# Pre-norm sum of squares of norms 2, 4 and 6 moved to GpSimd with a two-matmul statistic, plus a packed mask table, three opening MLP tiles and a changed scale split

A Trainium2 kernel in raw Bass, reviewed for correctness before it was run.

## The reference

~~~python
import jax, jax.numpy as jnp
from jax import lax
import numpy as np
D_MODEL = 1024
BATCH = 1
SEQ = 512
DEPTH = 2
HEAD_DIM = 64
FOX_HEADS = 16
SWA_Q_HEADS = 16
SWA_KV_HEADS = 2
SWA_GROUP = SWA_Q_HEADS // SWA_KV_HEADS
WINDOW = 128
BLOCK = 128
D_FF = 4 * D_MODEL
ROPE_THETA = 10000.0
NORM_EPS = 1e-6
N_MIXERS = 2
N_FOX = (DEPTH + 1) // 2
N_SWA = DEPTH // 2
FOX_IN = 3 * FOX_HEADS * HEAD_DIM + FOX_HEADS
SWA_IN = (SWA_Q_HEADS + 2 * SWA_KV_HEADS) * HEAD_DIM
kernel_name = "fox_swa_sink_hybrid_sandwich"
def rms_norm(x, g):
    xf = x.astype(jnp.float32)
    y = xf * lax.rsqrt(jnp.mean(xf * xf, axis=-1, keepdims=True) + NORM_EPS)
    return (y * g.astype(jnp.float32)).astype(x.dtype)
def rope(x, positions):
    half = HEAD_DIM // 2
    inv_freq = 1.0 / (ROPE_THETA ** (jnp.arange(0, HEAD_DIM, 2, dtype=jnp.float32) / HEAD_DIM))
    ang = positions.astype(jnp.float32)[..., None] * inv_freq
    cos = jnp.cos(ang)[:, :, None, :].astype(x.dtype)
    sin = jnp.sin(ang)[:, :, None, :].astype(x.dtype)
    x1, x2 = x[..., :half], x[..., half:]
    return jnp.concatenate([x1 * cos - x2 * sin, x2 * cos + x1 * sin], axis=-1)
def fox_attention(h, w_in, b_f, w_out):
    B, S, _ = h.shape
    nb = S // BLOCK
    hd_all = FOX_HEADS * HEAD_DIM
    proj = h @ w_in
    scale = HEAD_DIM ** -0.5
    q = proj[..., :hd_all].reshape(B, S, FOX_HEADS, HEAD_DIM) * scale
    k = proj[..., hd_all:2 * hd_all].reshape(B, S, FOX_HEADS, HEAD_DIM)
    v = proj[..., 2 * hd_all:3 * hd_all].reshape(B, S, FOX_HEADS, HEAD_DIM)
    log_f = jax.nn.log_sigmoid((proj[..., 3 * hd_all:] + b_f).astype(jnp.float32))
    c = jnp.cumsum(log_f, axis=1).transpose(0, 2, 1)
    qb = q.transpose(0, 2, 1, 3).reshape(B, FOX_HEADS, nb, BLOCK, HEAD_DIM).transpose(2, 0, 1, 3, 4)
    cq = c.reshape(B, FOX_HEADS, nb, BLOCK).transpose(2, 0, 1, 3)
    kt = k.transpose(0, 2, 1, 3)
    vt = v.transpose(0, 2, 1, 3)
    key_pos = jnp.arange(S)
    def query_block(args):
        q_blk, c_blk, i = args
        s = jnp.einsum('bhqd,bhkd->bhqk', q_blk, kt, preferred_element_type=jnp.float32)
        s = s + c_blk[..., None] - c[:, :, None, :]
        q_pos = i * BLOCK + jnp.arange(BLOCK)
        s = jnp.where(key_pos[None, :] <= q_pos[:, None], s, -jnp.inf)
        p = jax.nn.softmax(s, axis=-1).astype(vt.dtype)
        return jnp.einsum('bhqk,bhkd->bhqd', p, vt)
    o = lax.map(query_block, (qb, cq, jnp.arange(nb)))
    o = o.transpose(1, 0, 3, 2, 4).reshape(B, S, hd_all)
    return o @ w_out
def swa_sink_attention(h, positions, w_in, sinks, w_out):
    B, S, _ = h.shape
    nb = S // BLOCK
    qd = SWA_Q_HEADS * HEAD_DIM
    kvd = SWA_KV_HEADS * HEAD_DIM
    proj = h @ w_in
    scale = HEAD_DIM ** -0.5
    q = rope(proj[..., :qd].reshape(B, S, SWA_Q_HEADS, HEAD_DIM), positions) * scale
    k = rope(proj[..., qd:qd + kvd].reshape(B, S, SWA_KV_HEADS, HEAD_DIM), positions)
    v = proj[..., qd + kvd:].reshape(B, S, SWA_KV_HEADS, HEAD_DIM)
    q = q.reshape(B, nb, BLOCK, SWA_KV_HEADS, SWA_GROUP, HEAD_DIM)
    k = k.reshape(B, nb, BLOCK, SWA_KV_HEADS, HEAD_DIM)
    v = v.reshape(B, nb, BLOCK, SWA_KV_HEADS, HEAD_DIM)
    def band(t):
        prev = jnp.pad(t, ((0, 0), (1, 0), (0, 0), (0, 0), (0, 0)))[:, :-1]
        return jnp.concatenate([prev, t], axis=2)
    kb, vb = band(k), band(v)
    s = jnp.einsum('bnqhgd,bnshd->bhgnqs', q, kb, preferred_element_type=jnp.float32)
    qi = jnp.arange(BLOCK)[:, None]
    kj = jnp.arange(2 * BLOCK)[None, :]
    diff = qi + BLOCK - kj
    in_window = (diff >= 0) & (diff < WINDOW)
    key_exists = (jnp.arange(nb)[:, None, None] > 0) | (kj >= BLOCK)[None]
    mask = in_window[None] & key_exists
    s = jnp.where(mask, s, -jnp.inf)
    sink = sinks.astype(jnp.float32).reshape(SWA_KV_HEADS, SWA_GROUP)[None, :, :, None, None, None]
    m = jnp.maximum(jnp.max(s, axis=-1, keepdims=True), sink)
    e = jnp.exp(s - m)
    denom = jnp.sum(e, axis=-1, keepdims=True) + jnp.exp(sink - m)
    p = (e / denom).astype(vb.dtype)
    o = jnp.einsum('bhgnqs,bnshd->bnqhgd', p, vb).reshape(B, S, qd)
    return o @ w_out
def squared_relu_mlp(h, w_up, w_down):
    return jnp.square(jax.nn.relu(h @ w_up)) @ w_down
def setup_inputs(seed: int = 0) -> dict:
    key = jax.random.key(seed)
    ks = jax.random.split(key, 14)
    f32 = jnp.float32
    nrm = lambda k, shape, s: jax.random.normal(k, shape, f32) * s
    return {
        "x": nrm(ks[0], (BATCH, SEQ, D_MODEL), 1.0),
        "positions": jnp.broadcast_to(jnp.arange(SEQ, dtype=jnp.int32)[None, :], (BATCH, SEQ)),
        "fox_w_in": nrm(ks[1], (N_FOX, D_MODEL, FOX_IN), D_MODEL ** -0.5),
        "fox_b_f": 3.0 + nrm(ks[2], (N_FOX, FOX_HEADS), 1.0),
        "fox_w_out": nrm(ks[3], (N_FOX, FOX_HEADS * HEAD_DIM, D_MODEL), (FOX_HEADS * HEAD_DIM) ** -0.5),
        "swa_w_in": nrm(ks[4], (N_SWA, D_MODEL, SWA_IN), D_MODEL ** -0.5),
        "swa_sinks": nrm(ks[5], (N_SWA, SWA_Q_HEADS), 0.5),
        "swa_w_out": nrm(ks[6], (N_SWA, SWA_Q_HEADS * HEAD_DIM, D_MODEL), (SWA_Q_HEADS * HEAD_DIM) ** -0.5),
        "norm_pre_mix": 1.0 + nrm(ks[7], (DEPTH, D_MODEL), 0.02),
        "norm_post_mix": 1.0 + nrm(ks[8], (DEPTH, D_MODEL), 0.02),
        "norm_pre_ffn": 1.0 + nrm(ks[9], (DEPTH, D_MODEL), 0.02),
        "norm_post_ffn": 1.0 + nrm(ks[10], (DEPTH, D_MODEL), 0.02),
        "mlp_w_up": nrm(ks[11], (DEPTH, D_MODEL, D_FF), D_MODEL ** -0.5),
        "mlp_w_down": nrm(ks[12], (DEPTH, D_FF, D_MODEL), D_FF ** -0.5),
    }
def reference(x, positions, fox_w_in, fox_b_f, fox_w_out, swa_w_in, swa_sinks, swa_w_out,
              norm_pre_mix, norm_post_mix, norm_pre_ffn, norm_post_ffn, mlp_w_up, mlp_w_down):
    for i in range(DEPTH):
        j = i // N_MIXERS
        h = rms_norm(x, norm_pre_mix[i])
        if i % N_MIXERS == 0:
            h = fox_attention(h, fox_w_in[j], fox_b_f[j], fox_w_out[j])
        else:
            h = swa_sink_attention(h, positions, swa_w_in[j], swa_sinks[j], swa_w_out[j])
        x = x + rms_norm(h, norm_post_mix[i])
        h = rms_norm(x, norm_pre_ffn[i])
        h = squared_relu_mlp(h, mlp_w_up[i], mlp_w_down[i])
        x = x + rms_norm(h, norm_post_ffn[i])
    return x
_drawn_inputs = setup_inputs
def setup_inputs(seed=0):
    import zlib
    import numpy as np
    out = dict(_drawn_inputs(seed))
    spreads = {}
    factors = {'swa_sinks': 7.165, 'norm_post_mix': 3.006, 'norm_pre_ffn': 3.299, 'norm_post_ffn': 10.1}
    for name, (base, spread) in spreads.items():
        noise = np.random.default_rng([zlib.crc32(name.encode()), seed]).standard_normal(out[name].shape)
        drawn = base * np.exp(spread * noise) if base else spread * noise
        out[name] = __import__('jax').numpy.asarray(drawn.astype(out[name].dtype))
    for name, factor in factors.items():
        out[name] = (out[name] * factor).astype(out[name].dtype)
    return out
~~~

## The kernel before

This version passed the check below.

Parts that the change does not touch are left out, as marked.

~~~python
from contextlib import ExitStack
import numpy as np
import concourse.bass as bass
from concourse import mybir
F32 = mybir.dt.float32
F32R = mybir.dt.float32r
I32 = mybir.dt.int32
ALU = mybir.AluOpType
ACT = mybir.ActivationFunctionType
AX_X = mybir.AxisListType.X
P = 128
SEQ = 512
D = 1024
D_FF = 4096
HD = 64
HEADS = 16
KV_HEADS = 2
GROUP = HEADS // KV_HEADS
NB = SEQ // P
KT = D // P
PAIRS = HEADS // 2
QD = HEADS * HD
KVD = KV_HEADS * HD
FOX_IN = 3 * QD + HEADS
EPS = 1e-6
SCALE = HD ** -0.5
NEG = -1e30
ROPE_THETA = 10000.0
RING = 4
RAW = 2
FIRST_SPLITS = (3, 6)
AHEAD = RING - 1
F_CHUNK = 16
CHUNKS = D_FF // P // F_CHUNK
HALVES = F_CHUNK // KT
W_FOX = 0
W_FOX_OUT = W_FOX + 1 + 3 * PAIRS
W_MLP = [W_FOX_OUT + KT, 0]
MLP_TILES = CHUNKS * (F_CHUNK + KT * HALVES)
W_SWA = W_MLP[0] + MLP_TILES
W_SWA_OUT = W_SWA + 2 + PAIRS
W_MLP[1] = W_SWA_OUT + KT
W_END = W_MLP[1] + MLP_TILES
G_FOX = 0
G_FOX_OUT = G_FOX + 1 + 3 * PAIRS
G_MLP = [G_FOX_OUT + KT, 0]
MLP_GROUPS = CHUNKS * (F_CHUNK + KT)
G_SWA = G_MLP[0] + MLP_GROUPS
G_SWA_OUT = G_SWA + 2 + PAIRS
G_MLP[1] = G_SWA_OUT + KT
EARLY = 6
TABLE_SLOT = HEADS - 1
FOX_OFF = [0, 128, 384, 768]
FOX_PT = [0, 512, 896, 1152]
FOX_P = 1280
SWA_P = NB * 2 * P
DIRECT = 2
DVE_SCALES = 2
def inv_freq():
    return np.float32(1) / (ROPE_THETA ** (np.arange(0, HD, 2) / HD)).astype(np.float32)
def two_pi_parts():
    rest, parts = 2 * np.pi, []
    for _ in range(5):
        step = 2.0 ** (np.floor(np.log2(rest)) - 5)
        parts.append(float(np.floor(rest / step) * step))
        rest -= parts[-1]
    return parts + [float(np.float32(rest))]
def trunk(nc, x, positions, fox_w_in, fox_b_f, fox_w_out, swa_w_in, swa_sinks, swa_w_out,
          norm_pre_mix, norm_post_mix, norm_pre_ffn, norm_post_ffn, mlp_w_up, mlp_w_down, out):
    with ExitStack() as ctx:
        def sb(name, shape, dt=F32):
            return ctx.enter_context(nc.sbuf_tensor(name, shape, dt))
        def sem(name):
            return ctx.enter_context(nc.semaphore(name))
        xT = sb("xT", [P, KT, SEQ])
        yT = sb("yT", [P, KT, SEQ])
        h_hi = sb("h_hi", [P, KT, SEQ], F32R)
        h_lo = sb("h_lo", [P, KT, SEQ], F32R)
        w_raw = sb("w_raw", [P, RAW, KT, P])
        w_hi = sb("w_hi", [P, RING, KT, P], F32R)
        w_lo = sb("w_lo", [P, RING, KT, P], F32R)
        act = sb("act", [P, 32, SEQ], F32R)
        pt_hi = sb("pt_hi", [P, FOX_P], F32R)
        pt_lo = sb("pt_lo", [P, FOX_P], F32R)
        v_hi = sb("v_hi", [P, 2, NB, P], F32R)
        v_lo = sb("v_lo", [P, 2, NB, P], F32R)
        tmp = sb("tmp", [P, 4, SEQ])
        rstd = sb("rstd", [P, SEQ])
        cos_t = sb("cos_t", [P, SEQ])
        sin_t = sb("sin_t", [P, SEQ])
        ident = sb("ident", [P, P])
        ones = sb("ones", [P, P])
        ident_r = sb("ident_r", [P, P], F32R)
        masks = sb("masks", [P, 2, 4 * P], F32R)
        gains = sb("gains", [P, 4, 2, KT])
        freq_row = sb("freq_row", [1, P])
        freq = sb("freq", [P, 1])
        sign = sb("sign", [P, 1])
        eps = sb("eps", [P, 1])
        b_f = sb("b_f", [P, 1])
        sinks = sb("sinks", [P, HEADS])
        nsinks = sb("nsinks", [P, HEADS])
        pool_flag = sb("pool_flag", [P, 1])
# ... lines 104 to 107 left out
        o_hi, o_lo = act[:, 0:8, :], act[:, 8:16, :]
        u_hi, u_lo = act[:, 0:F_CHUNK, :], act[:, F_CHUNK:2 * F_CHUNK, :]
        y_flat = yT[:, :, :].rearrange("p k t -> p (k t)")
        prob = [y_flat[:, h * FOX_P:(h + 1) * FOX_P] for h in range(2)]
        swa_prob = [y_flat[:, h * SWA_P:(h + 1) * SWA_P] for h in range(2)]
        rope = [y_flat[:, (5 + i) * SEQ:(6 + i) * SEQ] for i in range(3)]
        unrotated = [tmp[:, 1, :], tmp[:, 2, :]]
        swapped = [rope[0], tmp[:, 3, :]]
        x_in = y_flat.rearrange("p (b d) -> p b d", b=NB)
        mask_src = xT[:, KT - 2:KT, :]
        def fox_ops(p, side):
            s = 16 + 8 * (p % 2) + 4 * side
            return act[:, s, :], act[:, s + 1, :], act[:, s + 2, :], act[:, s + 3, :]
        def swa_q(p, side):
            s = 16 + 3 * (p % 2)
            return act[:, s + side, :], act[:, s + 2, :]
        def swa_q_low(p):
            return act[:, 22 + p % 2, :]
        k_rotated = y_flat[:, 2 * SWA_P:2 * SWA_P + SEQ]
        def swa_k(kv, side):
            return act[:, 24 + kv, :], act[:, 26 + 2 * kv + side, :]
        def fox_scaled(p):
            return (tmp[:, 1, :], tmp[:, 2, :]) if p else (y_flat[:, 0:SEQ], y_flat[:, SEQ:2 * SEQ])
        def half(side):
            return slice(HD * side, HD * side + HD)
        def bank(name):
            return ctx.enter_context(nc.psum_tensor(name, [P, SEQ], F32))
# ... lines 135 to 140 left out
        c_dram = nc.dram_tensor("c_scratch", (HEADS, 2, SEQ), F32R).ap()
# ... lines 142 to 152 left out
        const_done = sem("const_done")
        mask_done = sem("mask_done")
        freq_t = sem("freq_t")
        freq_done = sem("freq_done")
        angle_done = sem("angle_done")
        table_done = sem("table_done")
        xt_ready = sem("xt_ready")
        x_done = sem("x_done")
        sq_done = sem("sq_done")
        stat_done = sem("stat_done")
        ssq_done = sem("ssq_done")
        eps_set = sem("eps_set")
        r0_step = sem("r0_step")
        rstd_done = sem("rstd_done")
        hh_done = sem("hh_done")
        h_done = sem("h_done")
        yn_done = sem("yn_done")
        dve_step = sem("dve_step")
        squared = sem("squared")
        uhi_done = sem("uhi_done")
# ... lines 173 to 206 left out
        def group_bank(g):
            for base in G_MLP:
                if base <= g < base + MLP_GROUPS:
                    return mlp_acc[(g - base) % len(mlp_acc)]
            return acc[g % 2]
        def groups_before(g, looped):
            if looped:
                return g + 1 - len(mlp_acc)
            for base in G_MLP:
                if base <= g < base + MLP_GROUPS:
                    return max(base, g + 1 - len(mlp_acc))
            return g - 1
        def stats_before(norm):
            return norm // 2 * (KT + 2) + norm % 2 * KT
        block = ctx.enter_context(nc.Block())
        def fox_t(hd, i):
            return 7 * (hd // 2) + 1 + 3 * (hd % 2) + i
        FOX_S, FOX_T = HEADS * NB, PAIRS * 7
        SWA_T0 = FOX_T + 1
        @block.sync
        def _(sp):
            xr = x.rearrange("a (b p) d -> p (a b) d", p=P)
            for b in range(NB):
# ... lines 230 to 272 left out
        def _(pool):
            step = [0]
            def done(ins):
                step[0] += 1
                ins.then_inc(pool_step, 1)
                pool.wait_ge(pool_step, step[0])
            done(nc.gpsimd.memset(ident[:, :], 0.0))
            done(nc.gpsimd.affine_select(out=ident[:, :], in_=ident[:, :], compare_op=ALU.not_equal, fill=1.0,
                                         base=0, pattern=[[-1, P]], channel_multiplier=1))
            done(nc.gpsimd.memset(b_f[:, :], 0.0))
            nc.gpsimd.memset(ones[:, :], 1.0).then_inc(ident_done, 1)
            pool.wait_ge(ident_done, 1)
            for i, f in enumerate(inv_freq()):
                last = nc.gpsimd.memset(freq_row[0:1, :].rearrange("a (q i) -> a q i", i=HD // 2)[:, :, i], float(f))
            done(last)
            done(nc.gpsimd.memset(sign[:, :], 1.0))
            done(nc.gpsimd.memset(sign[0:32, :], -1.0))
            done(nc.gpsimd.memset(sign[64:96, :], -1.0))
            done(nc.gpsimd.memset(mask_src, 0.0))
            done(nc.gpsimd.memset(mask_src[:, 0, 0:P], NEG))
            for a, at, causal in ((0, 1, 1), (0, 2, 0), (0, 3, 1), (1, 0, 0), (1, 1, 1), (1, 2, 0), (1, 3, 1)):
                m = mask_src[:, a, at * P:(at + 1) * P]
                sgn = 1 if causal else -1
                done(nc.gpsimd.affine_select(out=m, in_=m, compare_op=ALU.is_ge if causal else ALU.is_gt, fill=NEG,
                                             base=0, pattern=[[-sgn, P]], channel_multiplier=sgn))
            nc.gpsimd.memset(pool_flag[:, :], 0.0).then_inc(const_done, 1)
            pool.wait_ge(const_done, 1)
            pool.wait_ge(xt_ready, KT)
            pool.dma_start(rope[2].bitcast(I32), positions.broadcast_to([P, SEQ])).then_inc(pos_landed, 16)
            for p in range(2):
                for side in range(2):
                    _, q2, _, k2 = fox_ops(p, side)
                    o = HD * (1 - side)
                    done(nc.gpsimd.memset(q2[half(1 - side), :].bitcast(F32), 0.0))
                    done(nc.gpsimd.memset(k2[half(1 - side), :].bitcast(F32), 0.0))
                    done(nc.gpsimd.memset(q2[o:o + 4, :].bitcast(F32), -1.0))
                    done(nc.gpsimd.memset(k2[o:o + 4, :].bitcast(F32), 1.0))
            pool.wait_ge(c_done, 1)
            pool.dma_start(c_dram[:, 0, :], pt_hi[P - HEADS:P, 0:SEQ]).then_inc(c_stored, 16)
            pool.dma_start(c_dram[:, 1, :], pt_lo[P - HEADS:P, 0:SEQ]).then_inc(c_stored, 16)
            pool.wait_ge(c_stored, 32)
            for p in range(PAIRS):
                if p >= 2:
                    pool.wait_ge(s_ready, 2 * NB * (p - 1))
                for side in range(2):
                    _, q2, _, k2 = fox_ops(p, side)
                    o = HD * (1 - side)
                    landed = aug_landed[p % 2] if p else aug0_landed[side]
                    pool.dma_start(q2[o:o + 2, :], c_dram[2 * p + side]).then_inc(landed, 16)
                    pool.dma_start(k2[o + 2:o + 4, :], c_dram[2 * p + side]).then_inc(landed, 16)
                if p == 0:
                    continue
                pool.wait_ge(hi_done, 2 * p + 1)
                for side in range(2):
                    q1, q2, _, _ = fox_ops(p, side)
                    pool.dma_start(q2[half(side), :], q1[half(side), :]).then_inc(aug_landed[p % 2], 16)
                pool.wait_ge(hi_done, 2 * p + 2)
                for side in range(2):
                    k1 = fox_ops(p, side)[2]
                    pool.dma_start(k1[half(1 - side), :], k1[half(side), :]).then_inc(aug_landed[p % 2], 16)
            pool.wait_ge(used, W_SWA)
            for kv in range(KV_HEADS):
                for side in range(2):
                    done(nc.gpsimd.memset(swa_k(kv, side)[1][half(1 - side), :].bitcast(F32), 0.0))
            nc.gpsimd.memset(pool_flag[:, :], 0.0).then_inc(aug_set, 1)
            def swap(i):
                pool.wait_ge(rot_done, i + 1)
                pool.wait_ge(rope_done, i - 1)
                for q in range(4):
                    pool.dma_start(swapped[i % 2][32 * (q ^ 1):32 * (q ^ 1) + 32, :],
                                   unrotated[i % 2][32 * q:32 * q + 32, :]).then_inc(swap_landed[i % 2], 16)
            def copy_q(p):
                pool.wait_ge(hi_done, 2 * PAIRS + 3 + p)
                for side in range(2):
                    q1, q2 = swa_q(p, side)
                    pool.dma_start(q1[half(side), :], q2[half(side), :]).then_inc(q_copied[p % 2], 16)
                pool.wait_ge(q_done, 2 + p)
                for side in range(2):
                    pool.dma_start(swa_q(p, side)[0][half(1 - side), :],
                                   swa_q_low(p)[half(side), :]).then_inc(q_copied[p % 2], 16)
            for p in range(DIRECT, PAIRS):
                swap(1 + p)
                copy_q(p)
        @block.tensor
        def _(pe):
            def project(n, g, rhs_hi, rhs_lo, k0=0, k1=KT, first=True, last=True, rhs_ready=None, starts=True,
                        looped=False, rw=0, rg=0):
                if k0 == 0 and starts:
                    pe.wait_ge(wlo_done, n + 1 + rw)
                    if first and g >= 2:
                        pe.wait_ge(acc_free, groups_before(g, looped) + rg)
                s, a = n % RING, group_bank(g)
                for k in range(k0, k1):
                    if rhs_ready:
                        rhs_ready(k)
                    nc.tensor.matmul(a[:, :], w_hi[:, s, k, :], rhs_hi(k), start=first and k == 0, stop=False)
                    nc.tensor.matmul(a[:, :], w_hi[:, s, k, :], rhs_lo(k), start=False, stop=False)
                    mm = nc.tensor.matmul(a[:, :], w_lo[:, s, k, :], rhs_hi(k), start=False,
                                          stop=last and k == KT - 1)
                return mm
            def finish(mm):
                mm.then_inc(used, 1)
            def of(t):
                return lambda k: t[:, k, :]
            def stat(norm, k):
                pe.wait_ge(sq_done, norm * KT + k + 1)
                nc.tensor.matmul(mix[norm % 2][:, :], ones[:, :], tmp[:, k % 2, :], start=(k == 0),
                                 stop=(k == KT - 1)).then_inc(stat_done, 1)
            def post_stat(norm):
                pe.wait_ge(ssq_done, (norm // 2 + 1) * (KT - 2))
                nc.tensor.matmul(mix[norm % 2][:, :], ones[:, :], rstd[:, :], start=True,
                                 stop=False).then_inc(stat_done, 1)
                pe.wait_ge(sq_done, (norm + 1) * KT)
                nc.tensor.matmul(mix[norm % 2][:, :], ones[:, :], tmp[:, (KT - 1) % 2, :], start=False,
                                 stop=True).then_inc(stat_done, 1)
            pe.wait_ge(ident_done, 1)
            for b in range(NB):
                pe.wait_ge(x_landed[b], 16)
                for k in range(KT):
                    mm = nc.tensor.transpose(x_banks[k][:, b * P:(b + 1) * P], x_in[:, b, k * P:(k + 1) * P],
                                             ident[:, :])
                    if b == NB - 1:
                        mm.then_inc(xt_ready, 1)
            def first_tiles(n, g, norm, count):
                for k in range(KT):
                    stat(norm, k)
                    pe.wait_ge(h_done, norm // 2 * KT + k + 1)
                    for i in range(count):
                        if k == 0:
                            pe.wait_ge(wlo_done, n + i + 1)
                        mm = project(n + i, g + i, of(h_hi), of(h_lo), k, k + 1, starts=False)
                        if k == KT - 1:
                            finish(mm)
            pe.wait_ge(x_done, 3)
            first_tiles(W_FOX, G_FOX, 0, 1)
            pe.wait_ge(const_done, 1)
            nc.tensor.transpose(mix[1][:, 0:1], freq_row[0:1, :], ident[0:1, 0:1]).then_inc(freq_t, 1)
            def fox_proj(pair, k0, k1):
                if pair == PAIRS:
                    return
                while k0 < k1:
                    j, a = divmod(k0, KT)
                    b = min(KT, a + k1 - k0)
# ... lines 416 to 419 left out
            def fox_logits(hd, qb):
# ... lines 421 to 428 left out
                if j == 0:
                    pe.wait_ge(mask_done, 1)
                if j >= 2:
                    pe.wait_ge(exp_done, j - 1)
                q1, q2, k1, k2 = fox_ops(p, side)
                n, qs = (qb + 1) * P, slice(qb * P, (qb + 1) * P)
                s = logit[j % 2]
                nc.tensor.matmul(s[:, 0:n], q1[:, qs], k1[:, 0:n], start=True, stop=False)
                nc.tensor.matmul(s[:, 0:n], q2[:, qs], k2[:, 0:n], start=False, stop=False)
                nc.tensor.matmul(s[:, qs], ident_r[:, :], masks[:, 0, P:2 * P], start=False,
                                 stop=True).then_inc(s_ready, 1)
            def fox_transposes(hd, i):
                j = fox_t(hd, i)
                if i == 0:
                    pe.wait_ge(prob_done, hd + 1)
                pe.wait_ge(t_free, j - 1) if j >= 2 else None
                at = 0
                for kb in ((0,), (1,), (2, 3))[i]:
                    for qb in range(kb, NB):
                        c = FOX_OFF[qb] + kb * P
                        mm = nc.tensor.transpose(trans[j % 2][:, at:at + P], prob[hd % 2][:, c:c + P], ident[:, :])
                        at += P
                mm.then_inc(t_ready, 1)
            def value_transposes(j, ready, count):
# ... lines 453 to 459 left out
            def fox_mix(hd):
# ... lines 461 to 472 left out
                mm.then_inc(pv_done, 1)
            def steps(at, n):
                end = min(at + n, 3 * KT * PAIRS)
                while at < end:
# ... lines 477 to 479 left out
                    at += k1 - k0
            def early_out(w0, g0, heads0, k, o):
                pe.wait_ge(o_done, heads0 + 2 * k + 2)
                project(w0 + o, g0 + o, of(o_hi), of(o_lo), k, k + 1)
# ... lines 484 to 489 left out
            for h in range(HEADS):
# ... lines 491 to 515 left out
                if nxt:
                    fox_logits(h + 1, 2)
                steps(at + 8, 2)
                early(k_out + 2)
                fox_transposes(h, 2)
                if nxt:
                    fox_logits(h + 1, 3)
                steps(at + 10, 2)
            fox_mix(HEADS - 1)
            def out_proj(w0, g0, norm, heads0):
                for o in range(KT):
                    finish(project(w0 + o, g0 + o, of(o_hi), of(o_lo), EARLY if o < 2 else 0, KT, rhs_ready=(
                        lambda k: pe.wait_ge(o_done, heads0 + 2 * k + 2)) if o == 0 else None))
                post_stat(norm)
            def mlp(layer, norm):
                w0, g0 = W_MLP[layer], G_MLP[layer]
                first_tiles(w0, g0, norm, 2)
                for i in range(2, RING):
                    finish(project(w0 + i, g0 + i, of(h_hi), of(h_lo)))
                for c in range(CHUNKS):
                    with pe.Fori(1 if c == 0 else 0, F_CHUNK // RING) as it:
                        r = it * RING
                        for i in range(RING):
                            finish(project(w0 + i, g0 + i, of(h_hi), of(h_lo), looped=True, rw=r, rg=r))
                    w0, g0 = w0 + F_CHUNK, g0 + F_CHUNK
                    done = (layer * CHUNKS + c) * F_CHUNK
                    def down(i, rw, rg):
                        for hf in range(HALVES):
                            def u(t):
                                return lambda k: t[:, hf * KT + k, :]
                            def u_ready(k):
                                pe.wait_ge(u_done, done + hf * KT + k + 1)
                            finish(project(w0 + i * HALVES + hf, g0 + i, u(u_hi), u(u_lo), first=hf == 0,
                                           last=hf == HALVES - 1, rhs_ready=u_ready if i == 0 else None,
                                           looped=True, rw=rw, rg=rg))
# ... lines 551 to 565 left out
            def swa_logits(hd, i):
# ... lines 567 to 571 left out
                        pe.wait_ge(q_copied[p % 2], 64 * (p // 2))
                    if p == 0:
                        pe.wait_ge(aug_set, 1)
                    if hd == GROUP:
                        pe.wait_ge(k_done, 1)
                pe.wait_ge(exp_done, j - 1)
                q1, q2 = swa_q(p, side)
                k1, k2 = swa_k(hd // GROUP, side)
                s = logit[j % 2]
                nc.tensor.matmul(s[:, :], ident_r[:, :], masks[:, i, :], start=True, stop=False)
                for e in range(2):
                    qb = 2 * i + e
                    k0 = max(qb - 1, 0) * P
                    to = s[:, e * 2 * P + (P if qb == 0 else 0):(e + 1) * 2 * P]
                    qs, ks = slice(qb * P, (qb + 1) * P), slice(k0, (qb + 1) * P)
                    nc.tensor.matmul(to, q1[:, qs], k1[:, ks], start=False, stop=False)
                    mm = nc.tensor.matmul(to, q2[:, qs], k2[:, ks], start=False, stop=e == 1)
                mm.then_inc(s_ready, 1)
            def swa_t(hd, i):
                return SWA_T0 + 2 * hd + i
            def swa_transposes(hd, i):
                j = swa_t(hd, i)
# ... lines 594 to 659 left out
        def _(sc):
            def split(n, r=0):
                if n >= W_END:
                    return
                sc.wait_ge(raw_landed[n % RAW], 16 * (n // RAW + 1) + r * (16 // RAW))
                if n >= RING:
                    sc.wait_ge(used, n - RING + 1 + r)
                nc.scalar.activation(w_hi[:, n % RING, :, :], w_raw[:, n % RAW, :, :], ACT.Copy).then_inc(whi_done, 1)
            def squares(norm, k, src, ready, count):
                sc.wait_ge(ready, count)
                to = tmp[:, k % 2, :]
                if norm % 2:
                    if k == 0:
                        to = rstd[:, :]
                    elif k >= 3:
                        sc.wait_ge(ssq_done, norm // 2 * (KT - 2) + k - 2)
                elif k >= 2:
                    sc.wait_ge(stat_done, stats_before(norm) + k - 1)
                nc.scalar.activation(to, src, ACT.Square).then_inc(sq_done, 1)
            def root(norm):
                sc.wait_ge(stat_done, stats_before(norm + 1))
                if norm == 0:
                    sc.wait_ge(eps_set, 1)
                nc.scalar.activation(tmp[:, 3, :], mix[norm % 2][:, :], ACT.Ln, scale=1.0 / D,
                                     bias=eps[:, 0:1]).then_inc(r0_step, 1)
                sc.wait_ge(r0_step, 2 * norm + 1)
                nc.scalar.activation(tmp[:, 3, :], tmp[:, 3, :], ACT.Exp, scale=-0.5).then_inc(r0_step, 1)
            def pre_tiles(kind, layer, norm, n=None, splits=()):
                i = norm // 2
                for k in range(KT):
                    sc.wait_ge(x_done, i * KT + k + 1)
                    nc.scalar.activation(h_hi[:, k, :], xT[:, k, :], ACT.Copy,
                                         scale=gains[:, kind, layer, k:k + 1]).then_inc(hh_done, 1)
                    squares(norm, k, xT[:, k, :], x_done, i * KT + k + 1)
# ... lines 694 to 699 left out
            with nc.allow_non_contiguous_dma(reason="small vectors, feature-major"):
                for i, g in enumerate((norm_pre_mix, norm_post_mix, norm_pre_ffn, norm_post_ffn)):
                    for layer in range(2):
                        sc.dma_start(gains[:, i, layer, :], g[layer].rearrange("(k p) -> p k", p=P)).then_inc(
                            gain0_landed if i == layer == 0 else small_landed, 16)
                sc.wait_ge(ident_done, 1)
                sc.dma_start(b_f[P - HEADS:P, :], fox_b_f.rearrange("a h -> h a")).then_inc(small_landed, 16)
            sc.dma_start(sinks[:, :], swa_sinks.broadcast_to([P, HEADS])).then_inc(small_landed, 16)
            sc.wait_ge(const_done, 1)
            nc.scalar.activation(ident_r[:, :], ident[:, :], ACT.Copy)
            nc.scalar.activation(masks[:, :, :], mask_src, ACT.Copy).then_inc(mask_done, 1)
            split(0)
            sc.wait_ge(gain0_landed, 16)
            pre_tiles(0, 0, 0, W_FOX + AHEAD, FIRST_SPLITS)
            gate_rows = slice(P - 32, P)
            sc.wait_ge(gate_step, 1)
            nc.scalar.activation(tmp[gate_rows, 3, :], tmp[gate_rows, 3, :], ACT.Exp).then_inc(gate_act, 1)
            sc.wait_ge(gate_step, 2)
            nc.scalar.activation(tmp[gate_rows, 0, :], tmp[gate_rows, 0, :], ACT.Ln).then_inc(gate_act, 1)
            def fox_exp(hd, qb):
                j, n = hd * NB + qb, (qb + 1) * P
# ... lines 721 to 740 left out
            def high_v(j, slot):
                sc.wait_ge(t_ready, j + 1)
                nc.scalar.activation(v_hi[:, slot, :, :].rearrange("p b n -> p (b n)"), trans[j % 2][:, :],
                                     ACT.Copy).then_inc(vh_done, 1)
            def high_t(j, at, n, free):
                sc.wait_ge(t_ready, j + 1)
                if free:
                    sc.wait_ge(pv_done, free)
                nc.scalar.activation(pt_hi[:, at:at + n], trans[j % 2][:, 0:n], ACT.Copy).then_inc(th_done, 1)
            def fox_high_t(hd, i):
                high_t(fox_t(hd, i), FOX_PT[i], (512, 384, 384)[i], hd)
            def high_o(hd, rows):
                p, side = divmod(hd % HEADS, 2)
                sc.wait_ge(pv_done, hd + 1)
                nc.scalar.activation(o_hi[half(side), p, :], mix[hd % 2][rows, :], ACT.Copy).then_inc(oh_done, 1)
            fox_high_q(0)
            split(W_FOX + RING)
# ... lines 758 to 797 left out
            high_o(HEADS - 1, half(1))
            def out_proj(layer, w0, g0, norm):
                for o in range(KT):
                    split(w0 + o + AHEAD)
# ... lines 802 to 804 left out
            def mlp(layer, norm):
                n, g = W_MLP[layer], G_MLP[layer]
                for c in range(CHUNKS):
                    def hidden(j, r=0):
                        i = (layer * CHUNKS + c) * F_CHUNK + j
                        sc.wait_ge(acc_free, g + j + 1 + r)
                        nc.scalar.activation(u_hi[:, j + r, :], tmp[:, j % 2, :], ACT.Square).then_inc(uhi_done, 1)
                        if i >= 2:
                            sc.wait_ge(u_done, i - 1 + r)
                        nc.scalar.activation(tmp[:, 2 + j % 2, :], tmp[:, j % 2, :], ACT.Square).then_inc(squared, 1)
                    if c == 0:
                        for j in range(RING):
# ... lines 817 to 850 left out
            def unrotated_copy(g, i):
                sc.wait_ge(used, g + 1 + W_SWA - G_SWA)
                if i >= DIRECT + 3:
                    sc.wait_ge(swap_landed[i % 2], 64 * ((i - 3) // 2))
                nc.scalar.activation(unrotated[i % 2], acc[g % 2][:, :], ACT.Copy).then_inc(rot_done, 1)
            def swa_high_k(kv):
                sc.wait_ge(rope_done, 1)
# ... lines 858 to 861 left out
            def swa_high_q(p):
                sc.wait_ge(rope_done, 2 + p)
                if p < DIRECT:
                    for side in range(2):
                        nc.scalar.activation(swa_q(p, side)[0][half(side), :], rope[2][half(side), :], ACT.Copy,
                                             scale=SCALE)
                nc.scalar.activation(swa_q(p, 0)[1], rope[2], ACT.Copy, scale=SCALE).then_inc(hi_done, 1)
            def swa_scale(hd):
                sc.wait_ge(rden_done, hd + 1)
# ... lines 871 to 931 left out
            for k in range(KT):
                sc.wait_ge(fin_ready, k + 1)
                nc.scalar.activation(yT[:, k, :], trans[k % 2][:, :], ACT.Copy).then_inc(fin_done, 1)
        @block.vector
        def _(ve):
# ... lines 937 to 948 left out
            def root(norm, n=None):
# ... lines 950 to 958 left out
                ve.wait_ge(rstd_done, norm + 1)
            def add_squares(norm, k):
                if 1 <= k <= KT - 2:
                    if k >= 2:
                        ve.wait_ge(ssq_done, norm // 2 * (KT - 2) + k - 1)
                    ve.wait_ge(sq_done, norm * KT + k + 1)
                    nc.vector.tensor_tensor(rstd[:, :], rstd[:, :], tmp[:, k % 2, :], ALU.add).then_inc(ssq_done, 1)
            def scaled_y(kind, layer, k, before):
                if k >= 2:
# ... lines 968 to 970 left out
            def add_y(k, count):
                ve.wait_ge(yn_done, count)
                nc.vector.tensor_tensor(xT[:, k, :], xT[:, k, :], tmp[:, 2 + k % 2, :], ALU.add).then_inc(x_done, 1)
            def low_h(kind, layer, k, base):
                ve.wait_ge(hh_done, base + k + 1)
# ... lines 976 to 991 left out
            def gates():
# ... lines 993 to 1008 left out
                own(nc.vector.tensor_copy(pt_hi[r, 0:SEQ], e))
                nc.vector.tensor_tensor(pt_lo[r, 0:SEQ], e, f32(pt_hi[r, 0:SEQ]), ALU.subtract).then_inc(c_done, 1)
            def low_q(src, q1, high, end):
                for side in range(2):
# ... lines 1013 to 1036 left out
            def value_copy(n, g):
                ve.wait_ge(used, n + 1)
                nc.vector.tensor_copy(tmp[:, 0, :], acc[g % 2][:, :]).then_inc(acc_free, 1)
            def low_v(j, slot, i):
                ve.wait_ge(vh_done, i + 1)
                nc.vector.tensor_tensor(v_lo[:, slot, :, :].rearrange("p b n -> p (b n)"), trans[j % 2][:, :],
                                        f32(v_hi[:, slot, :, :].rearrange("p b n -> p (b n)")),
                                        ALU.subtract).then_inc(t_free, 1)
            def low_t(i, j, at, n):
                ve.wait_ge(th_done, i + 1)
                nc.vector.tensor_tensor(pt_lo[:, at:at + n], trans[j % 2][:, 0:n], f32(pt_hi[:, at:at + n]),
# ... lines 1048 to 1057 left out
            def fox_max(hd, qb):
                j = hd * NB + qb
                ve.wait_ge(s_ready, j + 1)
                nc.vector.reduce_max(nmax[:, hd % 2, qb:qb + 1], logit[j % 2][:, 0:(qb + 1) * P], AX_X,
                                     negate=True).then_inc(max_done, 1)
            def fox_norm(hd):
                ve.wait_ge(exp_done, (hd + 1) * NB)
# ... lines 1065 to 1089 left out
            def rotate_sin(i):
# ... lines 1091 to 1095 left out
                nc.vector.tensor_tensor(k_rotated if i == 0 else rope[2], swapped[i % 2], rope[1],
                                        ALU.add).then_inc(rope_done, 1)
            def swa_low_k(kv, hi, end):
                ve.wait_ge(hi_done, hi)
# ... lines 1100 to 1104 left out
            def swa_low_q(p):
# ... lines 1106 to 1108 left out
                else:
                    ve.wait_ge(hi_done, 2 * PAIRS + 3 + p)
                    nc.vector.scalar_tensor_tensor(swa_q_low(p), rope[2], SCALE, f32(swa_q(p, 0)[1]), ALU.mult,
                                                   ALU.subtract).then_inc(q_done, 1)
            def out_proj(w0, g0, norm):
                for o in range(KT):
                    split(w0 + o + AHEAD)
                    ve.wait_ge(used, w0 + o + 1)
                    nc.vector.tensor_copy(yT[:, o, :], acc[(g0 + o) % 2][:, :]).then_inc(acc_free, 1)
                    add_squares(norm, o - 1)
            def mlp(layer, norm):
                n, g = W_MLP[layer], G_MLP[layer]
                for c in range(CHUNKS):
# ... lines 1122 to 1150 left out
                    else:
                        for o in range(KT):
# ... lines 1153 to 1155 left out
                            nc.vector.tensor_tensor(yT[:, o, :], group_bank(g + o)[:, :], yT[:, o, :],
                                                    ALU.add).then_inc(acc_free, 1)
                            add_squares(norm, o - 1)
                    n, g = n + KT * HALVES, g + KT
# ... lines 1160 to 1184 left out
            for k in range(KT):
                ve.wait_ge(xt_ready, k + 1)
                if k == 0:
                    ve.wait_ge(mask_done, 1)
                nc.vector.tensor_copy(xT[:, k, :], x_banks[k][:, :]).then_inc(x_done, 1)
                if k == 0:
                    split(0)
# ... lines 1192 to 1256 left out
            post_pre(3, 0, 3, 0, 1)
            ve.wait_ge(stat_done, stats_before(5))
            value_copy(W_SWA, G_SWA)
            root(4)
            ve.wait_ge(table_done, 1)
            own(nc.vector.tensor_tensor(cos_t[:, :], cos_t[:, :], rstd[:, :], ALU.mult))
            rotate_cos(G_SWA + 1, 0)
            nc.vector.tensor_tensor(tmp[:, 0, :], tmp[:, 0, :], rstd[:, :], ALU.mult).then_inc(v_scaled, 1)
            split(W_SWA + AHEAD)
            own(nc.vector.tensor_tensor(sin_t[:, :], sin_t[:, :], rstd[:, :], ALU.mult))
# ... lines 1267 to 1311 left out
_INS = ["x", "positions", "fox_w_in", "fox_b_f", "fox_w_out", "swa_w_in", "swa_sinks", "swa_w_out",
        "norm_pre_mix", "norm_post_mix", "norm_pre_ffn", "norm_post_ffn", "mlp_w_up", "mlp_w_down"]
def kernel(**inputs):
# ... lines 1315 to 1320 left out
    for name in _INS:
        a = _np.ascontiguousarray(inputs[name])
        arrays[f"in_{name}_dram"] = a
        args.append(nc.dram_tensor(f"in_{name}_dram", a.shape, _mybir.dt.from_np(a.dtype), kind="ExternalInput").ap())
    args.append(nc.dram_tensor("out_0_dram", (1, SEQ, D), F32, kind="ExternalOutput").ap())
# ... lines 1326 to 1329 left out
~~~

## The change

For the pre-norms after the first, ScalarE still squares each feature tile, but GpSimd now sums tiles 0 to 6 into a new buffer `sq_sum`. TensorE then needs two fp32 statistics matmuls instead of eight, issued after the opening projection tiles. The freed TensorE time lets the MLP open with `AHEAD` tiles interleaved over k. The mask table shrinks from eight blocks to six overlapping ones, which helps pay for the new buffer, and `DVE_SCALES` drops to 1 to rebalance VectorE against ScalarE.

~~~diff
--- before.py
+++ after.py
@@ -54,9 +54,9 @@
 FOX_PT = [0, 512, 896, 1152]
 FOX_P = 1280
 SWA_P = NB * 2 * P
 DIRECT = 2
-DVE_SCALES = 2
+DVE_SCALES = 1
 def inv_freq():
     return np.float32(1) / (ROPE_THETA ** (np.arange(0, HD, 2) / HD)).astype(np.float32)
 def two_pi_parts():
     rest, parts = 2 * np.pi, []
@@ -85,14 +85,15 @@
         v_hi = sb("v_hi", [P, 2, NB, P], F32R)
         v_lo = sb("v_lo", [P, 2, NB, P], F32R)
         tmp = sb("tmp", [P, 4, SEQ])
         rstd = sb("rstd", [P, SEQ])
+        sq_sum = sb("sq_sum", [P, SEQ])
         cos_t = sb("cos_t", [P, SEQ])
         sin_t = sb("sin_t", [P, SEQ])
         ident = sb("ident", [P, P])
         ones = sb("ones", [P, P])
         ident_r = sb("ident_r", [P, P], F32R)
-        masks = sb("masks", [P, 2, 4 * P], F32R)
+        masks = sb("masks", [P, 6 * P], F32R)
         gains = sb("gains", [P, 4, 2, KT])
         freq_row = sb("freq_row", [1, P])
         freq = sb("freq", [P, 1])
         sign = sb("sign", [P, 1])
@@ -113,9 +114,9 @@
         rope = [y_flat[:, (5 + i) * SEQ:(6 + i) * SEQ] for i in range(3)]
         unrotated = [tmp[:, 1, :], tmp[:, 2, :]]
         swapped = [rope[0], tmp[:, 3, :]]
         x_in = y_flat.rearrange("p (b d) -> p b d", b=NB)
-        mask_src = xT[:, KT - 2:KT, :]
+        mask_src = xT[:, KT - 2:KT, :].rearrange("p k t -> p (k t)")[:, 0:6 * P]
         def fox_ops(p, side):
             s = 16 + 8 * (p % 2) + 4 * side
             return act[:, s, :], act[:, s + 1, :], act[:, s + 2, :], act[:, s + 3, :]
         def swa_q(p, side):
@@ -159,8 +160,9 @@
         xt_ready = sem("xt_ready")
         x_done = sem("x_done")
         sq_done = sem("sq_done")
         stat_done = sem("stat_done")
+        xsq_done = sem("xsq_done")
         ssq_done = sem("ssq_done")
         eps_set = sem("eps_set")
         r0_step = sem("r0_step")
         rstd_done = sem("rstd_done")
@@ -216,9 +218,9 @@
                 if base <= g < base + MLP_GROUPS:
                     return max(base, g + 1 - len(mlp_acc))
             return g - 1
         def stats_before(norm):
-            return norm // 2 * (KT + 2) + norm % 2 * KT
+            return KT + 2 * (norm - 1) if norm else 0
         block = ctx.enter_context(nc.Block())
         def fox_t(hd, i):
             return 7 * (hd // 2) + 1 + 3 * (hd % 2) + i
         FOX_S, FOX_T = HEADS * NB, PAIRS * 7
@@ -288,11 +290,11 @@
             done(nc.gpsimd.memset(sign[:, :], 1.0))
             done(nc.gpsimd.memset(sign[0:32, :], -1.0))
             done(nc.gpsimd.memset(sign[64:96, :], -1.0))
             done(nc.gpsimd.memset(mask_src, 0.0))
-            done(nc.gpsimd.memset(mask_src[:, 0, 0:P], NEG))
-            for a, at, causal in ((0, 1, 1), (0, 2, 0), (0, 3, 1), (1, 0, 0), (1, 1, 1), (1, 2, 0), (1, 3, 1)):
-                m = mask_src[:, a, at * P:(at + 1) * P]
+            done(nc.gpsimd.memset(mask_src[:, 0:P], NEG))
+            for at, causal in ((1, 1), (2, 0), (3, 1), (4, 0), (5, 1)):
+                m = mask_src[:, at * P:(at + 1) * P]
                 sgn = 1 if causal else -1
                 done(nc.gpsimd.affine_select(out=m, in_=m, compare_op=ALU.is_ge if causal else ALU.is_gt, fill=NEG,
                                              base=0, pattern=[[-sgn, P]], channel_multiplier=sgn))
             nc.gpsimd.memset(pool_flag[:, :], 0.0).then_inc(const_done, 1)
@@ -329,8 +331,17 @@
                 pool.wait_ge(hi_done, 2 * p + 2)
                 for side in range(2):
                     k1 = fox_ops(p, side)[2]
                     pool.dma_start(k1[half(1 - side), :], k1[half(side), :]).then_inc(aug_landed[p % 2], 16)
+            def add_squares(norm):
+                for k in range(1, KT - 1):
+                    pool.wait_ge(sq_done, norm * KT + k + 1)
+                    n = (norm // 2 - 1) * (KT - 2) + k
+                    if k >= 2:
+                        pool.wait_ge(xsq_done, n - 1)
+                    nc.gpsimd.tensor_tensor(sq_sum[:, :], sq_sum[:, :], tmp[:, k % 2, :], ALU.add).then_inc(xsq_done, 1)
+            add_squares(2)
+            add_squares(4)
             pool.wait_ge(used, W_SWA)
             for kv in range(KV_HEADS):
                 for side in range(2):
                     done(nc.gpsimd.memset(swa_k(kv, side)[1][half(1 - side), :].bitcast(F32), 0.0))
@@ -352,8 +363,9 @@
                                    swa_q_low(p)[half(side), :]).then_inc(q_copied[p % 2], 16)
             for p in range(DIRECT, PAIRS):
                 swap(1 + p)
                 copy_q(p)
+            add_squares(6)
         @block.tensor
         def _(pe):
             def project(n, g, rhs_hi, rhs_lo, k0=0, k1=KT, first=True, last=True, rhs_ready=None, starts=True,
                         looped=False, rw=0, rg=0):
@@ -392,18 +404,28 @@
                     mm = nc.tensor.transpose(x_banks[k][:, b * P:(b + 1) * P], x_in[:, b, k * P:(k + 1) * P],
                                              ident[:, :])
                     if b == NB - 1:
                         mm.then_inc(xt_ready, 1)
+            def x_stat(norm):
+                pe.wait_ge(xsq_done, norm // 2 * (KT - 2))
+                nc.tensor.matmul(mix[norm % 2][:, :], ones[:, :], sq_sum[:, :], start=True,
+                                 stop=False).then_inc(stat_done, 1)
+                pe.wait_ge(sq_done, (norm + 1) * KT)
+                nc.tensor.matmul(mix[norm % 2][:, :], ones[:, :], tmp[:, (KT - 1) % 2, :], start=False,
+                                 stop=True).then_inc(stat_done, 1)
             def first_tiles(n, g, norm, count):
                 for k in range(KT):
-                    stat(norm, k)
+                    if norm == 0:
+                        stat(norm, k)
                     pe.wait_ge(h_done, norm // 2 * KT + k + 1)
                     for i in range(count):
                         if k == 0:
                             pe.wait_ge(wlo_done, n + i + 1)
                         mm = project(n + i, g + i, of(h_hi), of(h_lo), k, k + 1, starts=False)
                         if k == KT - 1:
                             finish(mm)
+                if norm > 0:
+                    x_stat(norm)
             pe.wait_ge(x_done, 3)
             first_tiles(W_FOX, G_FOX, 0, 1)
             pe.wait_ge(const_done, 1)
             nc.tensor.transpose(mix[1][:, 0:1], freq_row[0:1, :], ident[0:1, 0:1]).then_inc(freq_t, 1)
@@ -434,9 +456,9 @@
                 n, qs = (qb + 1) * P, slice(qb * P, (qb + 1) * P)
                 s = logit[j % 2]
                 nc.tensor.matmul(s[:, 0:n], q1[:, qs], k1[:, 0:n], start=True, stop=False)
                 nc.tensor.matmul(s[:, 0:n], q2[:, qs], k2[:, 0:n], start=False, stop=False)
-                nc.tensor.matmul(s[:, qs], ident_r[:, :], masks[:, 0, P:2 * P], start=False,
+                nc.tensor.matmul(s[:, qs], ident_r[:, :], masks[:, P:2 * P], start=False,
                                  stop=True).then_inc(s_ready, 1)
             def fox_transposes(hd, i):
                 j = fox_t(hd, i)
                 if i == 0:
@@ -528,10 +550,10 @@
                         lambda k: pe.wait_ge(o_done, heads0 + 2 * k + 2)) if o == 0 else None))
                 post_stat(norm)
             def mlp(layer, norm):
                 w0, g0 = W_MLP[layer], G_MLP[layer]
-                first_tiles(w0, g0, norm, 2)
-                for i in range(2, RING):
+                first_tiles(w0, g0, norm, AHEAD)
+                for i in range(AHEAD, RING):
                     finish(project(w0 + i, g0 + i, of(h_hi), of(h_lo)))
                 for c in range(CHUNKS):
                     with pe.Fori(1 if c == 0 else 0, F_CHUNK // RING) as it:
                         r = it * RING
@@ -577,9 +599,9 @@
                 pe.wait_ge(exp_done, j - 1)
                 q1, q2 = swa_q(p, side)
                 k1, k2 = swa_k(hd // GROUP, side)
                 s = logit[j % 2]
-                nc.tensor.matmul(s[:, :], ident_r[:, :], masks[:, i, :], start=True, stop=False)
+                nc.tensor.matmul(s[:, :], ident_r[:, :], masks[:, 2 * i * P:(2 * i + 4) * P], start=True, stop=False)
                 for e in range(2):
                     qb = 2 * i + e
                     k0 = max(qb - 1, 0) * P
                     to = s[:, e * 2 * P + (P if qb == 0 else 0):(e + 1) * 2 * P]
@@ -672,10 +694,15 @@
                     if k == 0:
                         to = rstd[:, :]
                     elif k >= 3:
                         sc.wait_ge(ssq_done, norm // 2 * (KT - 2) + k - 2)
-                elif k >= 2:
-                    sc.wait_ge(stat_done, stats_before(norm) + k - 1)
+                elif norm == 0:
+                    if k >= 2:
+                        sc.wait_ge(stat_done, k - 1)
+                elif k == 0:
+                    to = sq_sum[:, :]
+                elif k >= 3:
+                    sc.wait_ge(xsq_done, (norm // 2 - 1) * (KT - 2) + k - 2)
                 nc.scalar.activation(to, src, ACT.Square).then_inc(sq_done, 1)
             def root(norm):
                 sc.wait_ge(stat_done, stats_before(norm + 1))
                 if norm == 0:
@@ -706,9 +733,9 @@
                 sc.dma_start(b_f[P - HEADS:P, :], fox_b_f.rearrange("a h -> h a")).then_inc(small_landed, 16)
             sc.dma_start(sinks[:, :], swa_sinks.broadcast_to([P, HEADS])).then_inc(small_landed, 16)
             sc.wait_ge(const_done, 1)
             nc.scalar.activation(ident_r[:, :], ident[:, :], ACT.Copy)
-            nc.scalar.activation(masks[:, :, :], mask_src, ACT.Copy).then_inc(mask_done, 1)
+            nc.scalar.activation(masks[:, :], mask_src, ACT.Copy).then_inc(mask_done, 1)
             split(0)
             sc.wait_ge(gain0_landed, 16)
             pre_tiles(0, 0, 0, W_FOX + AHEAD, FIRST_SPLITS)
             gate_rows = slice(P - 32, P)
~~~

## The check

The check is the build for the chip, then a run in the instruction-level simulator with its race detector on. The run must end, and the outputs must be finite and agree with the reference within bounds. The ways it can end:

A. it passes
B. a data race: two accesses to the same memory (SBUF, PSUM or DRAM) that nothing orders, a PSUM bank conflict among them
C. a semaphore race: a wait that different increments can meet, or an increment or clear that is not ordered with a wait and can change what the wait sees
D. deadlock or hang: instructions wait on each other for ever, whether the build finds the cycle, the simulator stops, or the run times out
E. NaN or inf turns up in an output or on the way
F. wrong values: finite, but they differ from the reference by more than the check allows
G. a read of memory that was never written or still holds another tile's data, or an access out of bounds
H. the build refuses the kernel: no space, an operand or instruction that the hardware rules do not allow, or a check of the builder such as low-precision accumulation
I. the chip stops the program with an error

## The review, before the run

**Statistic counts.** Norm 0 still makes 8 increments of `stat_done` and every later norm makes 2. `KT + 2 * (norm - 1) if norm else 0` gives 0, 8, 10, 12, 14, 16, 18, 20, 22 for norms 0 to 8. ScalarE's `root` waits on `stats_before(norm + 1)`, which matches at every norm.

**`xsq_done`.** Each of norms 2, 4 and 6 adds k = 1..6, so the totals are 6, 12 and 18. `x_stat` waits on `norm // 2 * (KT - 2)`, the same numbers. Only GpSimd increments it.

**`sq_sum`.**
- ScalarE writes it at k = 0. The first GpSimd add waits for `sq_done >= norm*KT + 2`, which covers tiles 0 and 1.
- Later adds wait for the previous add through `xsq_done, n - 1`.
- The next norm overwrites it only after ScalarE's `root` has waited for both statistics matmuls. The `2 * norm + 1` count on `r0_step` shows that `root` runs for every norm.

**`tmp[:, 0:2]` as square slots.** The square for k >= 3 waits for add k − 2, the last reader of its slot. Tile 7 uses slot 1 after add 5, and `x_stat` waits for `(norm + 1) * KT`. Squares 1 and 2 have no wait, but the preceding post-norm's root already orders the old readers.

**Least trusted place: `x_stat` now follows `finish`.** Previously `used` implied that the statistics reads of `tmp` were over; now it does not.
- In SWA, `value_copy` writes `tmp[:, 0]`, but `ve.wait_ge(stat_done, stats_before(5))` precedes it. That is 16, the second matmul of norm 4.
- In the MLP, VectorE writes `tmp[:, j % 2]`. It needs `rstd`, which depends on ScalarE's root and hence on `stat_done`.
- The MLP drain body and the ScalarE order around `unrotated_copy` are not shown. That copy writes `tmp[:, 1]` and is safe if `root(4)` comes first, as its place on the critical path suggests.

**Deadlock.**
- GpSimd reaches `add_squares(2)` after the fox operand loads, all needed before attention ends.
- `add_squares(4)` precedes the `used, W_SWA` wait, but norm 4 comes after those tiles anyway. Its producers do not need `aug_set`.
- `add_squares(6)` follows the last `copy_q`, which SWA itself needs.
- ScalarE waits at k for add k − 2, which needs only square k − 2, so there is no cycle.

**Three opening tiles.**
- `out_proj` ends with `split(w0 + 7 + AHEAD)`, which is `W_MLP + 2`, so all three weights exist before `h_done`.
- `first_tiles` skips the `acc_free` wait. The old readers of the third bank precede `hh_done` and `h_done`.
- The bank list is not shown. The static loop body of four groups needs a length dividing four, and a separate list for only two banks would be pointless, so four banks are likely.
- `mix[0]` can hardly be in that list, since the earlier version would then have overwritten it under `root`. The statistic keeps its own bank.

**Masks.** The blocks are NEG, c, w, c, w, c (c causal, w window). The slice `2*i*P:(2*i+4)*P` gives NEG,c,w,c and then w,c,w,c, equal to the old rows. Fox reads block 1, which is causal. The flattened `xT` view is contiguous, and VectorE still waits for `mask_done` before overwriting it.

**Space.** Visible tensors came to about 211.3 KB per partition. The change adds 2048 bytes and removes 1024, giving about 212.4 KB. The Trainium skill page "SBUF — State Buffer" leaves about 208 KiB. Four unseen lines of small tensors and padding must fit in a few hundred bytes, which is tight but plausible.

**Operands and numerics.** The GpSimd add has fp32 SBUF operands only, which is legal. Summing in fp32 before the ones matmul changes only rounding order.

**`DVE_SCALES`.** Its uses are not shown. It reads as a split constant between two engines, and 1 is inside its likely range.

Chances: A 85%, B 5%, C 1%, D 3%, E 0.5%, F 1.5%, G 0.5%, H 3%, I 0.5%.

Forecast: A.

## The result

The version failed with a data race.

~~~text
RaceCondition: Serialization hazard (Pool instruction with Q7 core 4 writing SBUF partitions 64-79 then Pool instruction with Q7 core 0 writing SBUF partitions 64-79): the earlier instruction is Pool instruction #143 and engine Pool is only synchronized with Pool instructions through #142 when the current instruction issues; two Q7 cores both reading, or both writing, the same 16 SBUF partitions at the same time can corrupt data and hang the Pool engine (seen on trn2 hardware). Make the Pool engine wait for the earlier instruction's completion before it issues the current one.
Earlier instruction:
I-801 :  PL TensorTensor wait:S[xsq_done]>=11 out=[dt.float32@sq_sum_set:[[512, 128], [1, 512]]] in=[dt.float32@sq_sum_set:[[512, 128], [1, 512]], dt.float32@tmp_set:[[2048, 128], [1, 512]]] op=AluOpType.add  update:S[xsq_done]++1
Current instruction:
I-803 :  PL Memset wait:S[used]>=97 out=[dt.float32@act_set+1061888:[[16384, 64], [1, 512]]] mode=Const constant=0  update:S[pool_step]++1
~~~

## The repair

A later version passed the same check. Against the failing version:

~~~diff
--- before.py
+++ after.py
@@ -333,18 +333,19 @@
                     k1 = fox_ops(p, side)[2]
                     pool.dma_start(k1[half(1 - side), :], k1[half(side), :]).then_inc(aug_landed[p % 2], 16)
             def add_squares(norm):
                 for k in range(1, KT - 1):
                     pool.wait_ge(sq_done, norm * KT + k + 1)
                     n = (norm // 2 - 1) * (KT - 2) + k
                     if k >= 2:
                         pool.wait_ge(xsq_done, n - 1)
                     nc.gpsimd.tensor_tensor(sq_sum[:, :], sq_sum[:, :], tmp[:, k % 2, :], ALU.add).then_inc(xsq_done, 1)
+                pool.wait_ge(xsq_done, norm // 2 * (KT - 2))
             add_squares(2)
             add_squares(4)
             pool.wait_ge(used, W_SWA)
             for kv in range(KV_HEADS):
                 for side in range(2):
                     done(nc.gpsimd.memset(swa_k(kv, side)[1][half(1 - side), :].bitcast(F32), 0.0))
             nc.gpsimd.memset(pool_flag[:, :], 0.0).then_inc(aug_set, 1)
             def swap(i):
                 pool.wait_ge(rot_done, i + 1)
~~~

## Why

**The fault.** The last GpSimd add of `add_squares(4)` is followed on the same engine by a memset that starts at a different partition. Nothing makes GpSimd wait for the add in between. The lines are:

- `nc.gpsimd.tensor_tensor(sq_sum[:, :], sq_sum[:, :], tmp[:, k % 2, :], ALU.add).then_inc(xsq_done, 1)`
- `pool.wait_ge(used, W_SWA)`
- `done(nc.gpsimd.memset(swa_k(kv, side)[1][half(1 - side), :].bitcast(F32), 0.0))`

**Identifying the earlier instruction.** The tool shows `wait:S[xsq_done]>=11`. In `add_squares`, `n = (norm // 2 - 1) * (KT - 2) + k`. For norm 4 and k = 6 this is 1 · 6 + 6 = 12, and the add waits for n − 1 = 11. It is therefore the last add of norm 4. Its completion raises `xsq_done` to 12.

**Identifying the current instruction.** The tool shows `wait:S[used]>=97`. `W_FOX_OUT` is 25, `W_MLP[0]` is 33 and `MLP_TILES` is 2 · (16 + 16) = 64, so `W_SWA` is 97. The output offset 1061888 is 64 · 16384 + 26 · 512, which is partition 64 of slot 26 of `act`. That is `swa_k(0, 0)[1][half(1), :]`, the first memset of the loop, over partitions 64 to 127.

**Why the two collide.** The add covers 128 partitions from partition 0, so Q7 core 4 writes partitions 64-79. The memset starts at partition 64, and the message assigns its first 16 partitions, again 64-79, to core 0. The two outputs, `sq_sum` and `act`, share no bytes. The hazard is two cores writing the same 16 partitions at once.

Core 0 can finish its share of the add and go on to the memset while core 4 is still writing. The Trainium skill page "GPSIMD Engine Reference" says that consecutive Pool instructions do not hold the cores back from one another.

**Why no wait covers it.** Inside `add_squares`, each add with k >= 2 waits for the one before it. After k = 6 the function returns with that last add unwaited, hence "only synchronized with Pool instructions through #142". The wait on `used` counts TensorE tiles up to the end of the first MLP. These precede norm 4, so reaching 97 says nothing about the add.

`x_stat` does wait for `xsq_done`, but that wait is on TensorE and does not hold GpSimd.

**The repair.** One line is added at the end of `add_squares`: `pool.wait_ge(xsq_done, norm // 2 * (KT - 2))`. For norm 4 the value is 12, reached only when the last add completes, because only these GpSimd adds increment the semaphore. GpSimd then cannot issue the memset early. This is a real order on completion, not a way round the checker.

The line also runs for norms 2 and 6, where the message did not require it. After norm 2 comes the first add of norm 4, which has the same start partition and span, so each core meets only its own partitions. After norm 6 the GpSimd program ends. The earlier passing version likewise issues several `freq_row` memsets in a row on partition 0 without waits.

The repair touches nothing else. The shared `sq_sum` protocol, the new `stats_before`, the packed masks, the three opening tiles and `DVE_SCALES = 1` all remain in the version that passed.

**What is not settled.** The messages do not show whether the failing run would have given right values without the detector. A wait placed only between `add_squares(4)` and the memsets should be enough by the same reasoning; it was not run.

## On a chip

The tool message says that two Q7 cores both writing the same 16 SBUF partitions at the same time can corrupt data and hang the Pool engine, seen on trn2 hardware, so the fault can do harm on a chip. The skill page on GPSIMD supports the missing barrier between consecutive Pool instructions; its own measured harm is stale reads, and neither version was run on a chip in what is shown.

## The review in hindsight

The review missed the fault while standing beside it. Under deadlock it wrote "`add_squares(4)` precedes the `used, W_SWA` wait, but norm 4 comes after those tiles anyway." That is true, and it also means the `used` wait is already met and cannot order the last add before the memset. The sentence was used only to rule out a cycle.

For `sq_sum` it noted "Later adds wait for the previous add through `xsq_done, n - 1`" and then looked only at the next norm's overwrite of the buffer. It did not ask which GpSimd instruction follows the k = 6 add, which no later add of that norm covers. The ordering check went buffer by buffer, and since `sq_sum` and `act` are different buffers, the pair was never compared.

Two things in the code pointed at it. The memset is on `half(1 - side)`, which for side 0 starts at partition 64, while the add starts at 0. And the GpSimd block wraps most of its memsets in `done`, which waits for the completion of the instruction it is given, whereas the new adds leave their last one open.

The place the review trusted least was `x_stat` after `finish`, with `tmp` and `unrotated_copy`, a different place. The review's findings on counts, masks and space agree with the later version that passed.

## What to carry to other kernels

When new instructions are put on GpSimd, check each seam with the GpSimd compute instructions before and after them, even if the two touch different buffers. If the start partitions differ, two Q7 cores can read, or write, the same 16 partitions at once, and program order does not separate them. A chain in which each step waits for the one before leaves its last step open. A wait on another engine's semaphore closes that step only if the awaited count cannot be reached before the step completes.
